# A change to a kernel

A Trainium2 kernel in Tile for eight cores. Each change is traced through the code before it is run; then its result is given, and at the end why.

## The inputs

From the reference program:

~~~python
D_MODEL = 1024
BATCH = 1
SEQ = 1024
DEPTH = 1
CHUNK = 64
HEAD_DIM = 64
SB_HEADS = 8
SB_WIDTH = SB_HEADS * HEAD_DIM
SW_Q_HEADS = 8
SW_KV_HEADS = 2
SW_GROUP = SW_Q_HEADS // SW_KV_HEADS
SW_WIDTH = SW_Q_HEADS * HEAD_DIM
SW_KV_WIDTH = SW_KV_HEADS * HEAD_DIM
WINDOW = 128
WINDOW_CHUNKS = WINDOW // CHUNK
Q_BLOCK = 128
N_BRANCH = 2
IN_WIDTH = 3 * SB_WIDTH + SW_WIDTH + 2 * SW_KV_WIDTH + N_BRANCH * D_MODEL
IN_SPLITS = (SB_WIDTH, 2 * SB_WIDTH, 3 * SB_WIDTH,
             3 * SB_WIDTH + SW_WIDTH,
             3 * SB_WIDTH + SW_WIDTH + SW_KV_WIDTH,
             3 * SB_WIDTH + SW_WIDTH + 2 * SW_KV_WIDTH,
             3 * SB_WIDTH + SW_WIDTH + 2 * SW_KV_WIDTH + D_MODEL)
PEER_HEADS = 8
PEER_NKEYS = 128
PEER_EXPERTS = PEER_NKEYS * PEER_NKEYS
PEER_QDIM = 256
PEER_HALF = PEER_QDIM // 2
PEER_TOPK = 16
PEER_BLOCK = 128
RMS_EPS = 1e-6
kernel_name = 'hybrid_sb_swa_peer_adaln_block'
_drawn_inputs = setup_float32
def setup_float32(seed: int = 0) -> dict:
    key = jax.random.key(0)
    ks = jax.random.split(key, 16)
    f32 = jnp.float32
    d = D_MODEL
    return {
        'x': jax.random.normal(ks[0], (BATCH, SEQ, d), f32),
        'c': jax.random.normal(ks[1], (BATCH, d), f32),
        'w_ada': jax.random.normal(ks[2], (DEPTH, d, 6 * d), f32) * d ** -0.5,
        'b_ada': jax.random.normal(ks[3], (DEPTH, 6 * d), f32) * 0.01,
        'norm1_g': 1.0 + 0.02 * jax.random.normal(ks[4], (DEPTH, d), f32),
        'w_in': jax.random.normal(ks[5], (DEPTH, d, IN_WIDTH), f32) * d ** -0.5,
        'sb_proj': jax.random.normal(ks[6], (DEPTH, SB_WIDTH, d), f32) * SB_WIDTH ** -0.5,
        'sw_proj': jax.random.normal(ks[7], (DEPTH, SW_WIDTH, d), f32) * SW_WIDTH ** -0.5,
        'sw_sinks': jax.random.normal(ks[8], (DEPTH, SW_Q_HEADS), f32),
        'w_out': jax.random.normal(ks[9], (DEPTH, d, d), f32) * d ** -0.5,
        'norm2_g': 1.0 + 0.02 * jax.random.normal(ks[10], (DEPTH, d), f32),
        'peer_wq': jax.random.normal(ks[11], (DEPTH, d, PEER_HEADS * PEER_QDIM), f32) * d ** -0.5,
        'peer_sub_keys': jax.random.normal(ks[12], (DEPTH, PEER_HEADS, 2, PEER_NKEYS, PEER_HALF), f32) * PEER_HALF ** -0.5,
        'peer_u': jax.random.normal(ks[13], (DEPTH, PEER_EXPERTS, d), f32) * d ** -0.5,
        'peer_v': jax.random.normal(ks[14], (DEPTH, PEER_EXPERTS, d), f32) * PEER_HEADS ** -0.5,
        'final_g': 1.0 + 0.02 * jax.random.normal(ks[15], (d,), f32),
    }
def setup_float32(seed=0):
    import zlib
    import numpy as np
    out = dict(_drawn_inputs(seed))
    spreads = {}
    factors = {'b_ada': 3.125,
     'norm1_g': 3.929,
     'sw_sinks': 187.392,
     'norm2_g': 10.487,
     'final_g': 22.541}
    for name, (base, spread) in spreads.items():
        noise = np.random.default_rng([zlib.crc32(name.encode()), seed]).standard_normal(out[name].shape)
        drawn = base * np.exp(spread * noise) if base else spread * noise
        out[name] = jnp.asarray(drawn.astype(out[name].dtype))
    for name, factor in factors.items():
        out[name] = (out[name] * factor).astype(out[name].dtype)
    return out
def setup_inputs():
    return {k: jnp.asarray(v).astype(jnp.bfloat16) for k, v in setup_float32(0).items()}
~~~

## The kernel

This version passes the check below.

~~~python
from concourse import mybir
import concourse.bass as bass
BF = mybir.dt.bfloat16
H = mybir.dt.float16
F = mybir.dt.float32
FR = mybir.dt.float32r
I32 = mybir.dt.int32
A = mybir.ActivationFunctionType
O = mybir.AluOpType
X = mybir.AxisListType.X
GROUPS = [list(range(8))]
NEG = -1.0e6
KB = 1024
CORES = ("core_a", "core_b", "hbm")
def input_shard_spec():
    return {
        "w_ada": (None, None, CORES),
        "b_ada": (None, CORES),
        "peer_u": (None, CORES, None),
        "peer_v": (None, CORES, None),
        "sw_sinks": (None, CORES),
    }
def kernel(tc, ins, outs):
    with tc.sbuf_pool(name="sb", bufs=1) as P, tc.psum_pool(name="ps", bufs=1) as PS:
        body(tc, ins, outs, P, PS)
def body(tc, ins, outs, P, PS, dbg=None, stop=None):
    nc = tc.nc
    v, s, g, pe = nc.vector, nc.scalar, nc.gpsimd, nc.tensor
    uid = [0]
    def T(shape, dt, kb, name):
        uid[0] += 1
        return P.tile(shape, dt, name=f"{name}_{uid[0]}", tag=f"{name}_{uid[0]}", offset=int(kb * KB))
    def PA(name, dt=F):
        return PS.tile([128, 1024], dt, name=name, tag="A", bufs=2)
    def PB(name, dt=F):
        return PS.tile([128, 512 if dt == F else 1024], dt, name=name, tag="B", bufs=2)
    def P1(name, tag, dt=F):
        return PS.tile([128, 512 if dt == F else 1024], dt, name=name, tag=tag, bufs=1)
    def exchange(out, in_, **kw):
        with tc.collective(replica_groups=GROUPS, shared_outs=[out], sems=1) as cc:
            (r,) = cc.sems
            inc = cc.remote_dma_broadcast_einops(out, in_, remote_sem=r, **kw)
            cc.wait_inc(r, inc, acquire=[out])
    ident = T([128, 128], BF, 168, "ident")
    identh = T([128, 128], H, 168.25, "identh")
    identf = T([128, 128], F, 168.5, "identf")
    sbmask = T([128, 128], BF, 169, "sbmask")
    swbias = T([128, 256], BF, 169.25, "swbias")
    iota_b = T([128, 128], BF, 169.75, "iota_b")
    modT = T([128, 8, 6], F, 170, "modT")
    smallv = T([128, 128], F, 170.25, "smallv")
    fg_b = T([128, 1024], BF, 170.75, "fg_b")
    g1_b = T([128, 1024], F, 172.75, "g1_b")
    E8 = T([8, 8, 128], FR, 176.75, "E8")
    x1 = T([128, 1024], F, 184.75, "x1")
    xown = T([128, 1024], BF, 188.75, "xown")
    nidx = T([128, 128], I32, 190.75, "nidx")
    payl = T([128, 50], I32, 191.25, "payl")
    gvec = T([128, 2, 8], F, 191.5, "gvec")
    pid = nc.sync.partition_id()
    kvh = pid // 4
    cvec = T([128, 8], BF, 166, "cvec")
    bada = T([1, 768], BF, 0, "bada")
    gb16 = T([8, 2, 128], BF, 1.5, "gb16")
    sink1 = T([128, 1], BF, 167.75, "sink1")
    wada = T([128, 8, 768], BF, 96, "wada")
    wb = T([128, 8, 640], BF, 128, "wb")
    nc.sync.dma_start(out=cvec[:], in_=ins["c"][0].rearrange("(p k) -> p k", k=8))
    nc.sync.dma_start(out=bada[:], in_=ins["b_ada"][:, :])
    wv = ins["w_ada"][0].rearrange("(p k) n -> p k n", k=8)
    for q in range(2):
        nc.sync.dma_start(out=wada[:, 4 * q:4 * q + 4, :], in_=wv[:, 4 * q:4 * q + 4, :])
    nc.sync.dma_start(out=gb16[:, 0, :], in_=ins["norm1_g"][0].rearrange("(k p) -> k p", p=128))
    nc.sync.dma_start(out=gb16[:, 1, :], in_=ins["norm2_g"][0].rearrange("(k p) -> k p", p=128))
    nc.sync.dma_start(out=sink1[:], in_=ins["sw_sinks"][0:1, 0:1].to_broadcast([128, 1]))
    wi = ins["w_in"][0].rearrange("(k p) n -> p k n", p=128)
    for hf in range(2):
        nc.sync.dma_start(out=xown[hf * 64:hf * 64 + 64, :], in_=ins["x"][0, bass.ds(pid * 64 + hf * 512, 64), :])
    cols = ((0, 64, pid * 64 + 1536), (64, 64, pid * 64), (128, 64, kvh * 64 + 2048), (192, 64, pid * 64 + 512),
            (256, 64, pid * 64 + 1024), (320, 64, kvh * 64 + 2176), (384, 128, pid * 128 + 2304), (512, 128, pid * 128 + 3328))
    for c0, n, src in cols[:4]:
        nc.sync.dma_start(out=wb[:, :, c0:c0 + n], in_=wi[:, :, bass.ds(src, n)])
    onesf = T([128, 128], F, 4, "onesf")
    zc = T([128, 128], F, 4.5, "zc")
    mf = T([128, 128], F, 5, "mf")
    iot = T([128, 128], F, 5.5, "iot")
    d0 = T([128, 256], F, 6, "d0")
    d1 = T([128, 256], F, 7, "d1")
    slopes = T([128, 8], F, 2.25, "slopes")
    slope = T([128, 1], F, 2.5, "slope")
    nhalf = smallv[:, 112:113]
    g.memset(nhalf, -0.5)
    g.memset(onesf[:], 1.0)
    g.affine_select(identf[:], onesf[:], pattern=[[-1, 128]], compare_op=O.is_equal, fill=0.0, base=0, channel_multiplier=1)
    v.tensor_copy(ident[:], identf[:])
    v.tensor_copy(identh[:], identf[:])
    g.memset(zc[:], 0.0)
    g.affine_select(mf[:], zc[:], pattern=[[-1, 128]], compare_op=O.is_gt, fill=NEG, base=0, channel_multiplier=1)
    v.tensor_copy(sbmask[:], mf[:])
    g.iota(iot[:], pattern=[[1, 128]], base=0, channel_multiplier=0, allow_small_or_imprecise_dtypes=True)
    v.tensor_copy(iota_b[:], iot[:])
    v.tensor_copy(E8[:], identf[0:8, 0:8].unsqueeze(2).to_broadcast([8, 8, 128]))
    for h in range(8):
        g.memset(slopes[:, h:h + 1], -8.0 * 2.0 ** (-(h + 1)))
    nc.sync.dma_start(out=slope[:], in_=slopes[:, bass.ds(pid, 1)])
    g.iota(nidx[:], pattern=[[1, 128]], base=0, channel_multiplier=0)
    off = 0
    for a in range(8):
        n = 16 // (a + 1)
        g.iota(payl[:, off:off + n], pattern=[[1, n]], base=16 * a, channel_multiplier=0)
        off += n
    g.iota(payl[:, 42:50], pattern=[[16, 8]], base=128, channel_multiplier=0)
    with tc.high_priority(offset=-300):
        g.iota(d0[:], pattern=[[-1, 256]], base=128, channel_multiplier=1, allow_small_or_imprecise_dtypes=True)
        v.tensor_scalar(d1[:], d0[:], -1.0, None, op0=O.mult)
        v.tensor_tensor(d0[:], d0[:], d1[:], O.max)
        v.tensor_scalar(d0[:], d0[:], slope[:, 0:1], None, op0=O.mult)
        v.memset(d0[0:64, 0:64], NEG)
        v.memset(d0[0:64, 192:256], NEG)
        v.memset(d0[64:128, 0:128], NEG)
        v.tensor_copy(swbias[:], d0[:])
    csf = T([128, 8], F, 166.25, "csf")
    csh = T([128, 8], H, 166.5, "csh")
    one1 = T([1, 1], H, 166.75, "one1")
    mymod = T([128, 6], F, 167, "mymod")
    s.activation(csf[:], cvec[:], A.Silu)
    v.tensor_copy(csh[:], csf[:])
    v.memset(one1[:], 1.0)
    ps_m = PB("ps_m")
    for j in range(6):
        for k in range(8):
            pe.matmul(ps_m[:, j:j + 1], wada[:, k, j * 128:(j + 1) * 128], csh[:, k:k + 1], start=(k == 0), stop=False)
        pe.matmul(ps_m[:, j:j + 1], bada[0:1, j * 128:(j + 1) * 128], one1[:], start=False, stop=True)
    v.tensor_copy(mymod[:], ps_m[:, 0:6])
    exchange(modT[:], mymod[:], repeat="R p j -> S p R j")
    mod = modT[:].rearrange("p r j -> p (r j)")
    ps_g = PB("ps_g", BF)
    for i in range(2):
        pe.transpose(ps_g[:, i * 8:i * 8 + 8], gb16[0:8, i, :], ident[0:8, 0:8])
    v.tensor_copy(gvec[:].rearrange("p a k -> p (a k)"), ps_g[:, 0:16])
    a1, a2 = smallv[:, 32:40], smallv[:, 40:48]
    v.scalar_tensor_tensor(a1, mod[:, 8:16], 1.0, gvec[:, 0, :], O.add, O.mult)
    v.scalar_tensor_tensor(a2, mod[:, 32:40], 1.0, gvec[:, 1, :], O.add, O.mult)
    ssc = smallv[:, 0:2]
    xn1 = T([128, 1024], H, 8, "xn1")
    hown = [T([128, 4, 128], H, 80 + n, "hown") for n in range(2)]
    hT = [T([128, 8, 4, 128], H, 112 + 8 * n, "hT") for n in range(2)]
    s.activation(xn1[:], xown[:], A.Square, scale=1.0 / 32.0, accum_out=ssc[:, 0:1])
    v.tensor_scalar(ssc[:, 1:2], ssc[:, 0:1], 1e-6, None, op0=O.add)
    g.tensor_tensor(ssc[:, 1:2], ssc[:, 1:2], nhalf, O.pow)
    v.tensor_scalar(xn1[:], xown[:], ssc[:, 1:2], None, op0=O.mult)
    pxs = [P1("pxa", "C", H), P1("pxb", "D", H)]
    for n in range(2):
        for k in range(4):
            b = n * 4 + k
            pe.transpose(pxs[k % 2][:, b * 128:(b + 1) * 128], xn1[:, b * 128:(b + 1) * 128], identh[:])
    for n in range(2):
        for k in range(4):
            b = n * 4 + k
            src = pxs[k % 2][:, b * 128:(b + 1) * 128]
            if k % 2 == 0:
                v.tensor_scalar(hown[n][:, k, :], src, a1[:, b:b + 1], mod[:, b:b + 1], op0=O.mult, op1=O.add)
            else:
                s.activation(hown[n][:, k, :], src, A.Identity, bias=mod[:, b:b + 1], scale=a1[:, b:b + 1])
    with tc.collective(replica_groups=GROUPS, shared_outs=[hT[0][:], hT[1][:]], sems=2) as cc:
        incs = [cc.remote_dma_broadcast_einops(hT[n][:], hown[n][:], remote_sem=cc.sems[n], repeat="R p k t -> S p R k t") for n in range(2)]
        for n in range(2):
            cc.wait_inc(cc.sems[n], incs[n], acquire=[hT[n][:]])
    E = mybir.EngineType
    ordered = dict(engines={E.PE, E.DVE, E.Activation, E.Pool})
    with tc.manual_schedule(engines={E.SP}):
        v.tensor_copy(wb[0:1, 0, 256:257], hown[1][0:1, 0, 0:1])
        for c0, n, src in cols[4:]:
            nc.sync.dma_start(out=wb[:, :, c0:c0 + n], in_=wi[:, :, bass.ds(src, n)])
        urs = []
        uv = ins["peer_u"][0].rearrange("(a p) d -> p a d", p=128)
        def uload(q):
            ur = T([128, 4, 1024], BF, (64, 72)[q % 2], "ur")
            if q < 2:
                g.tensor_copy(ur[0:1, 0, 0:1], hT[1][0:1, 0, 0, 0:1])
            nc.sync.dma_start(out=ur[:], in_=uv[:, 4 * q:4 * q + 4, :])
            urs.append(ur)
        uload(0)
        projs = [T([128, 4, 1024], BF, 138, "projs"), T([128, 4, 1024], BF, 176.75, "projs")]
        wo = T([128, 8, 1024], BF, 96, "wo")
        g.tensor_copy(projs[0][0:1, 0, 0:1], hT[1][0:1, 0, 0, 0:1])
        g.tensor_copy(wo[0:1, 0, 0:1], hT[1][0:1, 0, 0, 0:1])
        uload(1)
        for i, n in enumerate(("sb_proj", "sw_proj")):
            nc.sync.dma_start(out=projs[i][:], in_=ins[n][0].rearrange("(q p) n -> p q n", p=128))
        nc.sync.dma_start(out=wo[:], in_=ins["w_out"][0].rearrange("(k p) n -> p k n", p=128))
        nc.sync.dma_start(out=fg_b[:], in_=ins["final_g"][:].unsqueeze(0).to_broadcast([128, 1024]))
    row8 = T([8, 128], FR, 167.5, "row8")
    ps_t2 = PB("ps_t2")
    pe.transpose(ps_t2[0:8, 0:128], mod[:, 16:24], identf[:])
    v.tensor_copy(row8[:], ps_t2[0:8, 0:128])
    for n in range(2):
        ps_g1 = PB("ps_g1")
        for a in range(4):
            pe.matmul(ps_g1[:, a * 128:(a + 1) * 128], E8[:, 4 * n + a, :], row8[:], start=True, stop=True)
        s.mul(g1_b[:, n * 512:(n + 1) * 512], ps_g1[:], 0.5)
    qT = T([128, 1024], FR, 148, "qT")
    kT = [T([128, 1024], FR, 184.75, "kT"), T([128, 1024], FR, 152, "kT")]
    v.memset(kT[0][64:128, :].bitcast(F), 0.0)
    v.memset(kT[1][0:64, :].bitcast(F), 0.0)
    warm = smallv[:, 26:27]
    with tc.manual_schedule(**ordered):
        pps = {}
        for n in (0, 1):
            pp = PA("pp")
            for i in (1, 0):
                pps[i, n] = pp[:, i * 512:(i + 1) * 512]
        for m in range(2):
            for n in (0, 1):
                for i in (1, 0):
                    for k in range(4):
                        pe.matmul(pps[i, n].rearrange("p (a t) -> p a t", a=8), wb[:, 4 * m + k, i * 128:(i + 1) * 128],
                                  hT[m][:, :, k, 64 * n:64 * n + 64], start=(m == 0 and k == 0), stop=(m == 1 and k == 3))
        s.activation(warm, nhalf, A.Softplus)
        for n in (0, 1):
            ns = slice(n * 512, (n + 1) * 512)
            v.tensor_copy(kT[1][64:128, ns], pps[1, n][64:128])
            v.tensor_copy(kT[0][0:64, ns], pps[1, n][0:64])
            s.copy(qT[:, ns], pps[0, n])
    def zmm(j, tag="A"):
        z = PA("z") if tag == "A" else PB("z")
        W = 128 * (j + 1)
        for n in range((W + 511) // 512):
            c0, c1 = n * 512, min(W, n * 512 + 512)
            pe.matmul(z[:, c0:c1], qT[:, j * 128:(j + 1) * 128], kT[1][:, c0:c1], start=True, stop=True, skip_group_check=True)
            if c1 == W:
                pe.matmul(z[:, W - 128:W], ident[:], sbmask[:], start=False, stop=True, skip_group_check=True)
        return z, W
    sinkc = smallv[:, 48:49]
    v.tensor_copy(sinkc, sink1[:])
    mx, nm, den, es = smallv[:, 56:64], smallv[:, 64:72], smallv[:, 72:80], smallv[:, 80:88]
    pw = T([128, 8, 256], H, 0, "pw")
    pT = T([128, 8, 256], H, 4, "pT")
    vt = T([128, 8, 128], H, 156, "vt")
    gss = [T([128, 8, 2, 64], H, 158 + 2 * n, "gs") for n in range(2)]
    grs = [T([128, 8, 2, 64], H, 162 + 2 * n, "gr") for n in range(2)]
    UT = T([128, 16, 8, 128], BF, 32, "UT")
    Ls, zs, ats, scs = {}, {}, {}, {}
    def first(j):
        off = 8 * KB + 512 * sum(range(j + 2, 9))
        z, W = zmm(j)
        Ls[j] = T([128, W], F, off / KB, "L")
        s.activation(Ls[j][:], z[:, 0:W], A.Softplus, scale=0.125)
    def scan(j):
        L = Ls[j]
        v.tensor_tensor_scan(L[:, ::-1], L[:, ::-1], L[:, ::-1], 0.0, O.add, O.max)
    def second(j):
        zs[j] = zmm(j, "A" if j > 3 else "B")
    def wsub(j):
        z, W = zs[j]
        L = Ls[j]
        v.scalar_tensor_tensor(L[:], z[:, 0:W], 0.125, L[:], O.mult, O.subtract)
    def expw(j):
        ats[j] = T([128, 128 * (j + 1)], H, (28.25, 27.75, 27, 26, 26.25, 24.75, 23, 21)[j], "at")
        s.activation(ats[j][:], Ls[j][:], A.Exp)
    pvs = {}
    def values(hf, tag="D"):
        pv = P1("pv", tag)
        for m in range(2):
            for k in range(4):
                pe.matmul(pv[:].rearrange("p (a t) -> p a t", a=8), wb[:, 4 * m + k, 256:384], hT[m][:, :, k, 64 * hf:64 * hf + 64], start=(m == 0 and k == 0), stop=(m == 1 and k == 3))
        vT = T([128, 512], H, 95, "vT")
        s.copy(vT[:], pv[:])
        return vT
    def vturn(hf, vT, tag="D"):
        pv = P1("pv2", tag, H)
        for a in range(4):
            pe.transpose(pv[:, a * 128:(a + 1) * 128], vT[:, a * 128:(a + 1) * 128], identh[:])
        v.tensor_copy(vt[:, 4 * hf:4 * hf + 4, :].rearrange("p a d -> p (a d)"), pv[:, 0:512])
    def window(q):
        scw = P1("scw", "DC"[q % 2])
        sv = scw[:].rearrange("p (a n) -> p a n", n=256)
        scs[q] = sv
        for b in range(2):
            a = 2 * q + b
            qb = qT[:, a * 128:(a + 1) * 128]
            if a == 0:
                pe.matmul(sv[:, b, 0:128], qb, kT[0][:, 0:128], start=True, stop=True, skip_group_check=True)
                pe.matmul(sv[:, b, 128:256], qb, kT[0][:, 0:128], start=False, stop=True, skip_group_check=True)
            else:
                pe.matmul(sv[:, b, :], qb, kT[0][:, (a - 1) * 128:(a + 1) * 128], start=(b == 0), stop=True, skip_group_check=True)
            pe.matmul(sv[:, b, :], ident[:], swbias[:], start=False, stop=True, skip_group_check=True)
    def wmax(q):
        sv = scs[q]
        if q == 0:
            v.memset(sv[:, 0, 0:128], 8 * NEG)
        hs = slice(2 * q, 2 * q + 2)
        v.tensor_reduce(mx[:, hs], sv[:, :, :], X, O.max)
        v.tensor_scalar(mx[:, hs], mx[:, hs], 0.125, sinkc, op0=O.mult, op1=O.max)
        v.tensor_scalar(nm[:, hs], mx[:, hs], -1.0, None, op0=O.mult)
    def wexp(q):
        for b in range(2):
            a = 2 * q + b
            s.activation(pw[:, a, :], scs[q][:, b, :], A.Exp, bias=nm[:, a:a + 1], scale=0.125, accum_out=den[:, a:a + 1])
    def wnorm(hf):
        hs = slice(hf * 4, hf * 4 + 4)
        s.activation(es[:, hs], nm[:, hs], A.Exp, bias=sinkc, scale=1.0)
        v.tensor_tensor(den[:, hs], den[:, hs], es[:, hs], O.add)
        v.reciprocal(den[:, hs], den[:, hs])
        for a in range(hf * 4, hf * 4 + 4):
            (g if hf else v).tensor_scalar(pw[:, a, :], pw[:, a, :], den[:, a:a + 1], None, op0=O.mult)
    def wturn(hf):
        pt2 = PB("pt2", H)
        for b in range(8):
            pe.transpose(pt2[:, b * 128:(b + 1) * 128], pw[:, hf * 4 + b // 2, (b % 2) * 128:(b % 2 + 1) * 128], identh[:])
        v.tensor_copy(pT[:, hf * 4:hf * 4 + 4, :].rearrange("p a n -> p (a n)"), pt2[:])
    def turn(j):
        W = 128 * (j + 1)
        pt = PB("pt", H)
        for i in range(j + 1):
            pe.transpose(pt[:, i * 128:(i + 1) * 128], ats[j][:, i * 128:(i + 1) * 128], identh[:])
        atT = T([128, W], H, (30.75, 30.25, 29.5, 28.5, 9.5, 8, 29.5, 27.5)[j], "atT")
        (v.tensor_copy if j % 2 else s.copy)(atT[:, 0:W], pt[:, 0:W])
        return atT
    def outs_sb(j, atT, py):
        for i in range(j + 1):
            pe.matmul(py[0:64, (j % 4) * 128:(j % 4 + 1) * 128], vt[:, i, 0:64], atT[:, i * 128:(i + 1) * 128], start=(i == 0), stop=(i == j))
    def outs_sw(hf, py):
        for a in range(hf * 4, hf * 4 + 4):
            o = py[64:128, (a % 4) * 128:(a % 4 + 1) * 128]
            if a > 0:
                pe.matmul(o, vt[:, a - 1, 64:128], pT[:, a, 0:128], start=True, stop=False)
            pe.matmul(o, vt[:, a, 64:128], pT[:, a, 128:256], start=(a == 0), stop=True)
    def gates(i):
        n, j = i // 2, i % 2
        pv = PB("pvg")
        for m in range(2):
            for k in range(4):
                pe.matmul(pv[:].rearrange("p (a t) -> p a t", a=8), wb[:, 4 * m + k, 384 + 128 * j:512 + 128 * j],
                          hT[m][:, :, k, 64 * n:64 * n + 64], start=(m == 0 and k == 0), stop=(m == 1 and k == 3))
        return pv
    def gates2(i, pv):
        n, j = i // 2, i % 2
        s.activation(gss[n][:, :, j, :], pv[:].rearrange("p (a t) -> p a t", a=8), A.Tanh, scale=0.5)
    def uturn(i, tag="C"):
        pu = PB("pu", BF) if tag == "B" else P1("pu", tag, BF)
        for k in range(8):
            pe.transpose(pu[:, k * 128:(k + 1) * 128], urs[i // 4][:, i % 4, k * 128:(k + 1) * 128], ident[:])
        dst = UT[:, i, :, :].rearrange("p k e -> p (k e)")
        if i % 5 in (0, 2, 4):
            v.tensor_copy(dst, pu[:])
        else:
            s.copy(dst, pu[:])
    wqs = [T([128, 8, 1024], BF, 64, "wq"), T([128, 8, 1024], BF, 96, "wq")]
    wqv = ins["peer_wq"][0].rearrange("(k p) n -> p k n", p=128)
    h2h = T([128, 2, 8, 64], H, 146, "h2h")
    evs = [T([128, 8, 8, 64], H, 80, "every"), T([128, 8, 8, 64], H, 128, "every")]
    gS = [T([128, 16, 512], H, 112, "gS"), T([128, 16, 512], H, 80, "gS")]
    ss2 = smallv[:, 88:92]
    def ysend(hf, py):
        yT = T([128, 512], H, 95, "yT")
        s.copy(yT[:], py[:])
        ybuf = T([128, 8, 64], H, 166, "ybuf")
        exchange(ybuf[:], yT[:].rearrange("p (a t) -> p a t", t=64), rearrange="R p S t -> S p R t")
        return ybuf
    def merge(hf, ybuf):
        ys = T([128, 2, 4, 64], H, 167, "ys")
        for i in range(2):
            yv = ybuf[64 * i:64 * i + 64].rearrange("p (q b) t -> p b q t", b=2)
            v.tensor_copy(ys[0:64, i], yv[:, 0])
            v.tensor_copy(ys[64:128, i], yv[:, 1])
        psm = PA("psm")
        for i in range(2):
            for r in range(8):
                for q in range(4):
                    pe.matmul(psm[:, i * 512 + r * 64:i * 512 + r * 64 + 64], projs[i][:, q, r * 128:(r + 1) * 128], ys[:, i, q, :], start=(q == 0), stop=(q == 3))
        mm = [T([128, 8, 64], F, 88 + 2 * i, "mm") for i in range(2)]
        mT = T([128, 8, 64], H, 92, "mT")
        for i in range(2):
            v.scalar_tensor_tensor(mm[i][:], grs[hf][:, :, i, :], 1.0, psm[:, i * 512:(i + 1) * 512].rearrange("p (r t) -> p r t", r=8), O.add, O.mult)
        v.tensor_tensor(mT[:], mm[0][:], mm[1][:], O.add)
        return mT
    def project(hf, mT):
        hs = slice(hf * 64, hf * 64 + 64)
        xn2 = T([128, 1024], H, 93, "xn2")
        for n in range(2):
            cs = slice(n * 512, n * 512 + 512)
            po = PB("pso")
            for k in range(8):
                pe.matmul(po[hs, :], mT[:, k, :], wo[:, k, cs], start=(k == 0), stop=(k == 7))
            v.tensor_tensor(x1[hs, cs], po[hs, :], g1_b[hs, cs], O.mult)
            v.tensor_tensor(x1[hs, cs], x1[hs, cs], xown[hs, cs], O.add)
            s.activation(xn2[hs, cs], x1[hs, cs], A.Square, scale=1.0 / 32.0, accum_out=ss2[hs, n:n + 1])
        return xn2
    def norm2(hf, xn2):
        hs = slice(hf * 64, hf * 64 + 64)
        rs = ss2[hs, 3:4]
        v.tensor_scalar(rs, ss2[hs, 0:1], ss2[hs, 1:2], 1e-6, op0=O.add, op1=O.add)
        g.tensor_tensor(rs, rs, smallv[hs, 112:113], O.pow)
        v.tensor_scalar(xn2[hs, 0:512], x1[hs, 0:512], rs, None, op0=O.mult)
        s.activation(xn2[hs, 512:1024], x1[hs, 512:1024], A.Copy, scale=rs)
    def h2turn(hf, xn2, tags="CD"):
        hs = slice(hf * 64, hf * 64 + 64)
        phs = [P1("ph", tags[0], H), P1("ph", tags[1], H)] if tags != "BB" else [PB("ph", H), PB("ph", H)]
        for k in range(8):
            pe.transpose(phs[k % 2][:, k * 64:(k + 1) * 64], xn2[hs, k * 128:(k + 1) * 128], identh[hs, hs])
        for k in range(8):
            src = phs[k % 2][:, k * 64:(k + 1) * 64]
            if k % 2 == 0:
                v.tensor_scalar(h2h[:, hf, k, :], src, a2[:, k:k + 1], mod[:, 24 + k:25 + k], op0=O.mult, op1=O.add)
            else:
                s.activation(h2h[:, hf, k, :], src, A.Identity, bias=mod[:, 24 + k:25 + k], scale=a2[:, k:k + 1])
        exchange(evs[hf][:], h2h[:, hf], repeat="R p k t -> S p R k t")
    def speer(hf, e):
        pS = PA("pS")
        for b in range(2):
            o = pS[:, b * 512:(b + 1) * 512].rearrange("p (r t) -> p r t", r=8)
            for k in range(8):
                pe.matmul(o, UT[:, e + b, k, :], evs[hf][:, :, k, :], start=(k == 0), stop=(k == 7))
        s.activation(gS[hf][:, e:e + 2, :].rearrange("p e t -> p (e t)"), pS[:], A.Gelu)
    def wqload(q, dep):
        w = wqs[q // 2][:, :, (q % 2) * 512:(q % 2 + 1) * 512]
        g.tensor_copy(w[0:1, 0, 0:1], dep)
        nc.sync.dma_start(out=w, in_=wqv[:, :, q * 512:(q + 1) * 512])
    h = {}
    with tc.manual_schedule(engines={E.PE, E.DVE, E.Activation, E.Pool, E.SP}):
        first(3)
        first(2)
        scan(3)
        first(1)
        scan(2)
        first(0)
        scan(1)
        vT = values(0)
        scan(0)
        vturn(0, vT)
        window(1)
        first(7)
        second(3)
        wsub(3)
        wmax(1)
        first(6)
        second(2)
        wsub(2)
        window(0)
        first(5)
        second(1)
        wsub(1)
        wmax(0)
        first(4)
        second(0)
        wsub(0)
        expw(3)
        expw(2)
        g0 = gates(0)
        expw(1)
        expw(0)
        scan(7)
        wexp(1)
        wexp(0)
        h[3] = turn(3)
        gates2(0, g0)
        h[2] = turn(2)
        wnorm(0)
        g1 = gates(1)
        h[1] = turn(1)
        scan(6)
        h[0] = turn(0)
        py = P1("py", "D")
        outs_sb(3, h[3], py)
        outs_sb(2, h[2], py)
        wturn(0)
        gates2(1, g1)
        outs_sb(1, h[1], py)
        outs_sb(0, h[0], py)
        outs_sw(0, py)
        ybuf0 = ysend(0, py)
        exchange(grs[0][:], gss[0][:], rearrange="R p S j t -> S p R j t")
        window(3)
        scan(5)
        second(7)
        uturn(0, "B")
        wmax(3)
        scan(4)
        wsub(7)
        expw(7)
        vT = values(1)
        second(6)
        wexp(3)
        wsub(6)
        vturn(1, vT)
        expw(6)
        uturn(1)
        window(2)
        second(5)
        uturn(2)
        wsub(5)
        expw(5)
        wmax(2)
        wexp(2)
        h[7] = turn(7)
        second(4)
        wsub(4)
        expw(4)
        g2 = gates(2)
        wnorm(1)
        h[6] = turn(6)
        gates2(2, g2)
        g3 = gates(3)
        uturn(3)
        gates2(3, g3)
        mT = merge(0, ybuf0)
        for q in (2, 3):
            if q == 2:
                g.tensor_copy(urs[0][0:1, 0, 0:1], ybuf0[0:1, 0, 0:1])
            uload(q)
        h[5] = turn(5)
        xn2 = project(0, mT)
        uturn(4)
        h[4] = turn(4)
        norm2(0, xn2)
        uturn(5)
        wturn(1)
        h2turn(0, xn2, "BB")
        py = P1("py", "D")
        outs_sb(7, h[7], py)
        outs_sb(6, h[6], py)
        outs_sb(5, h[5], py)
        outs_sb(4, h[4], py)
        outs_sw(1, py)
        ybuf1 = ysend(1, py)
        exchange(grs[1][:], gss[1][:], rearrange="R p S j t -> S p R j t")
        for i in range(6, 16):
            uturn(i, "CBDB"[i % 4])
        for q in range(2):
            wqload(q, evs[0][0:1, 0, 0, 0:1])
        kraw = T([128, 16, 128], BF, 24, "kraw")
        nc.sync.dma_start(out=kraw[:], in_=ins["peer_sub_keys"][0].rearrange("h q n c -> n (h q) c"))
        for e in (0, 2):
            speer(0, e)
        mT = merge(1, ybuf1)
        speer(0, 4)
        xn2 = project(1, mT)
        for q in (2, 3):
            wqload(q, xn2[64:65, 0:1])
        speer(0, 6)
        norm2(1, xn2)
        speer(0, 8)
        h2turn(1, xn2)
        keyT = T([128, 16, 128], FR, 148, "keyT")
        for q in range(2):
            pk = P1("pk", "CD"[q], BF)
            for i in range(8):
                pe.transpose(pk[:, i * 128:(i + 1) * 128], kraw[:, q * 8 + i, :], ident[:])
            s.copy(keyT[:, q * 8:q * 8 + 8, :].rearrange("p a b -> p (a b)"), pk[:])
    for e in (10, 12, 14):
        speer(0, e)
    if stop == "x1":
        for n_, t_ in (("d_x1", x1), ("d_q", qT), ("d_k", kT), ("d_gr", gr), ("d_yb", ybuf)):
            dbg(n_, t_)
        return
    qf = T([128, 16, 128], FR, 4, "qf")
    sc = T([128, 16, 128], F, 12, "sc")
    sci = sc[:].bitcast(I32)
    sc2 = T([128, 16, 128], F, 20, "sc2")
    tv = T([128, 8, 2, 16], F, 28, "tv")
    tvf = tv[:].rearrange("p h q a -> p (h q) a")
    for q in range(4):
        pq = PB("pq")
        for i in range(4):
            hp = q * 4 + i
            for k in range(8):
                pe.matmul(pq[:, i * 128:(i + 1) * 128].rearrange("p (f t) -> p f t", f=2), wqs[hp // 8][:, k, (hp % 8) * 128:(hp % 8 + 1) * 128], h2h[:, :, k, :], start=(k == 0), stop=(k == 7))
        s.copy(qf[:, q * 4:q * 4 + 4, :].rearrange("p a b -> p (a b)"), pq[:])
        psc = P1("psc", "CD"[q % 2])
        for i in range(4):
            hp = q * 4 + i
            pe.matmul(psc[:, i * 128:(i + 1) * 128], qf[:, hp, :], keyT[:, hp, :], start=True, stop=True)
        v.scalar_tensor_tensor(
            sci[:, q * 4:q * 4 + 4, :], psc[:].bitcast(I32).rearrange("p (a b) -> p a b", a=4), -128,
            nidx[:].unsqueeze(1).to_broadcast([128, 4, 128]), O.bitwise_and, O.bitwise_or)
        for hp in range(q * 4, q * 4 + 4):
            v.max(tvf[:, hp, 0:8], sc[:, hp, :])
            v.match_replace(sc2[:, hp, :], tvf[:, hp, 0:8], sc[:, hp, :], -1e30)
            v.max(tvf[:, hp, 8:16], sc2[:, hp, :])
    ii = T([128, 256], I32, 29, "ii")
    idxf = T([128, 8, 2, 16], F, 30, "idxf")
    v.tensor_single_scalar(ii[:], tv[:].bitcast(I32).rearrange("p h q a -> p (h q a)"), 127, O.bitwise_and)
    v.tensor_copy(idxf[:].rearrange("p h q a -> p (h q a)"), ii[:])
    cand = T([128, 8, 50], F, 4, "cand")
    cand2 = T([128, 8, 50], F, 5.75, "cand2")
    off = 0
    for a in range(8):
        n = 16 // (a + 1)
        v.tensor_tensor(cand[:, :, off:off + n], tv[:, :, 0, a:a + 1].to_broadcast([128, 8, n]), tv[:, :, 1, 0:n], O.add)
        off += n
    v.tensor_tensor(cand[:, :, 42:50], tv[:, :, 0, 8:16], tv[:, :, 1, 0:1].to_broadcast([128, 8, 8]), O.add)
    candi = cand[:].bitcast(I32)
    v.scalar_tensor_tensor(candi, candi, -256, payl[:].unsqueeze(1).to_broadcast([128, 8, 50]), O.bitwise_and, O.bitwise_or)
    bv = T([128, 8, 16], F, 7.5, "bv")
    for h in range(8):
        v.max(bv[:, h, 0:8], cand[:, h, :])
        v.match_replace(cand2[:, h, :], bv[:, h, 0:8], cand[:, h, :], -1e30)
        v.max(bv[:, h, 8:16], cand2[:, h, :])
    ex = T([128, 8, 16], F, 8, "ex")
    gd = smallv[:, 96:104]
    v.tensor_tensor(ex[:], bv[:], bv[:, :, 0:1].to_broadcast([128, 8, 16]), O.subtract)
    s.activation(ex[:], ex[:], A.Exp)
    v.tensor_reduce(gd, ex[:], X, O.add)
    v.reciprocal(gd, gd)
    ijg = T([128, 3, 128], F, 10.5, "ijg")
    v.tensor_tensor(ijg[:, 2, :].rearrange("p (h k) -> p h k", h=8), ex[:], gd.unsqueeze(2).to_broadcast([128, 8, 16]), O.mult)
    bi = T([128, 2, 128], I32, 8.5, "bi")
    rk = T([128, 2, 128], F, 9.5, "rk")
    bvi = bv[:].bitcast(I32).rearrange("p h k -> p (h k)")
    v.tensor_single_scalar(bi[:, 0, :], bvi, 0xF0, O.bitwise_and)
    v.tensor_single_scalar(bi[:, 1, :], bvi, 0x0F, O.bitwise_and)
    v.tensor_copy(rk[:], bi[:])
    sel = T([128, 16, 128], BF, 12, "sel")
    for w in range(2):
        rv = rk[:, w, :].rearrange("p (h k) -> p h k", h=8)
        for a in range(16):
            v.scalar_tensor_tensor(
                sel[:, a, :].rearrange("p (h k) -> p h k", h=8), rv, float(16 * a if w == 0 else a),
                idxf[:, :, w, a:a + 1].to_broadcast([128, 8, 16]), O.is_equal, O.mult)
        v.tensor_tensor(sel[:, 0:8, :], sel[:, 0:8, :], sel[:, 8:16, :], O.add)
        v.tensor_tensor(sel[:, 0:4, :], sel[:, 0:4, :], sel[:, 4:8, :], O.add)
        v.tensor_tensor(sel[:, 0:2, :], sel[:, 0:2, :], sel[:, 2:4, :], O.add)
        v.tensor_tensor(ijg[:, w, :], sel[:, 0, :], sel[:, 1, :], O.add)
    ijgT = T([128, 3, 128], F, 166, "ijgT")
    pij = PB("pij")
    for w in range(3):
        pe.transpose(pij[:, w * 128:(w + 1) * 128], ijg[:, w, :], identf[:])
    v.tensor_copy(ijgT[:].rearrange("p a b -> p (a b)"), pij[:, 0:384])
    Vs = [T([128, 8, 1024], BF, 64, "V"), T([128, 8, 1024], BF, 96, "V")]
    vv = ins["peer_v"][0].rearrange("(a p) d -> p a d", p=128)
    for q in range(4):
        nc.sync.dma_start(out=Vs[q // 2][:, (q % 2) * 4:(q % 2) * 4 + 4, :], in_=vv[:, q * 4:q * 4 + 4, :])
    grecv = [T([128, 8, 16, 64], H, 144, "grecv"), T([128, 8, 16, 64], H, 128, "grecv")]
    for hf in range(2):
        gsend = T([128, 8, 16, 64], H, 16 * hf, "gsend")
        gsv = gsend[:].rearrange("p s i t -> p (s i) t")
        for tg in range(16):
            oa = T([128, 4, 128], H, 160 + 1 * (tg % 3), "oa")
            ob = T([128, 4, 128], H, 163 + 1 * (tg % 3), "ob")
            for u in range(4):
                t = hf * 64 + tg * 4 + u
                v.tensor_scalar(oa[:, u, :], iota_b[:], ijgT[:, 0, t:t + 1], ijgT[:, 2, t:t + 1], op0=O.is_equal, op1=O.mult)
                (g if u % 2 else v).tensor_scalar(ob[:, u, :], iota_b[:], ijgT[:, 1, t:t + 1], None, op0=O.is_equal)
            pg = PB("pg1")
            for u in range(4):
                pe.matmul(pg[:, u * 128:(u + 1) * 128], ob[:, u, :], oa[:, u, :], start=True, stop=True)
            dst = gsv[:, :, tg * 4:tg * 4 + 4].rearrange("p n t -> p t n")
            s.copy(dst, pg[:].rearrange("p (t n) -> p t n", t=4))
        if hf == 0:
            exchange(grecv[0][:], gsend[:], rearrange="R p S i t -> S p R i t")
    for e in range(0, 16, 2):
        speer(1, e)
    exchange(grecv[1][:], gsend[:], rearrange="R p S i t -> S p R i t")
    ov = outs[0][0].rearrange("(h r t) d -> h t r d", r=8, h=2)
    def weigh(hf):
        for e in range(16):
            w = gS[hf][:, e, :].rearrange("p (r t) -> p r t", r=8)
            v.tensor_tensor(w, w, grecv[hf][:, :, e, :], O.mult)
    x2s = [T([128, 1024], F, 160, "x2")] * 2
    ofs = [T([128, 1024], BF, 164, "of")] * 2
    xgs = [T([128, 1024], F, 32, "xg")] * 2
    s3 = smallv[:, 104:112]
    oalls = [T([128, 8, 1024], BF, 40, "oall")] * 2
    def produce(hf, gq):
        ysend = T([128, 8, 2, 64], H, 8 * hf + 2 * gq, "ysend")
        yr = T([128, 8, 2, 64], H, 16 + 8 * hf + 2 * gq, "yr")
        for b in range(2):
            dt = 2 * gq + b
            pV = P1("pV", "CD"[b])
            for e in range(16):
                pe.matmul(pV[:], Vs[e // 8][:, e % 8, dt * 128:(dt + 1) * 128], gS[hf][:, e, :], start=(e == 0), stop=(e == 15))
            dst = ysend[:, :, b, :]
            src = pV[:].rearrange("p (r t) -> p r t", r=8)
            if b == 0:
                v.tensor_scalar(dst, src, mod[:, 40 + dt:41 + dt], None, op0=O.mult)
            else:
                s.activation(dst, src, A.Copy, scale=mod[:, 40 + dt:41 + dt])
        exchange(yr[:], ysend[:], rearrange="R p S k t -> S p R k t")
        return yr
    def consume(hf, gq, yr):
        hs = slice(hf * 64, hf * 64 + 64)
        cs = slice(gq * 256, (gq + 1) * 256)
        x2, of, xg, oall = x2s[hf], ofs[hf], xgs[hf], oalls[hf]
        for w in (4, 2, 1):
            v.tensor_tensor(yr[:, 0:w], yr[:, 0:w], yr[:, w:2 * w], O.add)
        po = PB("po", H)
        for b in range(2):
            pe.transpose(po[hs, b * 128:(b + 1) * 128], yr[:, 0, b, :], identh[:])
        v.tensor_tensor(x2[hs, cs], po[hs, 0:256], x1[hs, cs], O.add)
        s.activation(of[hs, cs], x2[hs, cs], A.Square, scale=1.0 / 32.0, accum_out=s3[hs, gq:gq + 1])
        v.tensor_tensor(xg[hs, cs], x2[hs, cs], fg_b[hs, cs], O.mult)
        if gq == 3:
            v.tensor_reduce(s3[hs, 4:5], s3[hs, 0:4], X, O.add)
            v.tensor_scalar(s3[hs, 4:5], s3[hs, 4:5], 1e-6, None, op0=O.add)
            g.tensor_tensor(s3[hs, 4:5], s3[hs, 4:5], smallv[hs, 112:113], O.pow)
            v.tensor_scalar(of[hs, 0:640], xg[hs, 0:640], s3[hs, 4:5], None, op0=O.mult)
            s.activation(of[hs, 640:1024], xg[hs, 640:1024], A.Copy, scale=s3[hs, 4:5])
            exchange(oall[hs], of[hs, :], repeat="R p n -> S p R n")
            nc.sync.dma_start(out=ov[hf], in_=oall[hs])
    weigh(0)
    with tc.manual_schedule(**ordered):
        held = None
        for hf in range(2):
            for gq in range(4):
                yr = produce(hf, gq)
                if held is not None:
                    consume(*held)
                else:
                    weigh(1)
                held = (hf, gq, yr)
        consume(*held)
~~~

## The check

Each version is built for the chip and then run in the instruction-level simulator with its race detector on. The run must end, and the outputs must be finite and agree with the reference within bounds. A version can fail by a data race, a semaphore race, a deadlock, NaN or inf, wrong values, a read of memory that it has not written, or a refusal by the build. The simulator fills memory that was never written with NaN and refuses most reads of bytes that still belong to an earlier tile. Tile gives a tile its slot at its first write; tiles of one tag take their slots in the order in which the code first writes them, while other ready work may be reordered; a deadlock over slots is found when the kernel is built.

## Change 1, to the kernel above

~~~diff
--- before.py
+++ after.py
@@ -259,16 +259,16 @@
         ats[j] = T([128, 128 * (j + 1)], H, (28.25, 27.75, 27, 26, 26.25, 24.75, 23, 21)[j], "at")
         s.activation(ats[j][:], Ls[j][:], A.Exp)
     pvs = {}
-    def values(hf, tag="D"):
-        pv = P1("pv", tag)
+    def values(hf):
+        pv = PA("pv")[:, 0:512]
         for m in range(2):
             for k in range(4):
-                pe.matmul(pv[:].rearrange("p (a t) -> p a t", a=8), wb[:, 4 * m + k, 256:384], hT[m][:, :, k, 64 * hf:64 * hf + 64], start=(m == 0 and k == 0), stop=(m == 1 and k == 3))
+                pe.matmul(pv.rearrange("p (a t) -> p a t", a=8), wb[:, 4 * m + k, 256:384], hT[m][:, :, k, 64 * hf:64 * hf + 64], start=(m == 0 and k == 0), stop=(m == 1 and k == 3))
         vT = T([128, 512], H, 95, "vT")
-        s.copy(vT[:], pv[:])
+        s.copy(vT[:], pv)
         return vT
-    def vturn(hf, vT, tag="D"):
-        pv = P1("pv2", tag, H)
+    def vturn(hf, vT):
+        pv = PB("pv2", H)
         for a in range(4):
             pe.transpose(pv[:, a * 128:(a + 1) * 128], vT[:, a * 128:(a + 1) * 128], identh[:])
         v.tensor_copy(vt[:, 4 * hf:4 * hf + 4, :].rearrange("p a d -> p (a d)"), pv[:, 0:512])
@@ -315,7 +315,7 @@
         for i in range(j + 1):
             pe.transpose(pt[:, i * 128:(i + 1) * 128], ats[j][:, i * 128:(i + 1) * 128], identh[:])
         atT = T([128, W], H, (30.75, 30.25, 29.5, 28.5, 9.5, 8, 29.5, 27.5)[j], "atT")
-        (v.tensor_copy if j % 2 else s.copy)(atT[:, 0:W], pt[:, 0:W])
+        (v.tensor_copy if j < 4 or j % 2 else s.copy)(atT[:, 0:W], pt[:, 0:W])
         return atT
     def outs_sb(j, atT, py):
         for i in range(j + 1):
@@ -328,21 +328,21 @@
             pe.matmul(o, vt[:, a, 64:128], pT[:, a, 128:256], start=(a == 0), stop=True)
     def gates(i):
         n, j = i // 2, i % 2
-        pv = PB("pvg")
+        pv = PA("pvg")[:, 0:512]
         for m in range(2):
             for k in range(4):
-                pe.matmul(pv[:].rearrange("p (a t) -> p a t", a=8), wb[:, 4 * m + k, 384 + 128 * j:512 + 128 * j],
+                pe.matmul(pv.rearrange("p (a t) -> p a t", a=8), wb[:, 4 * m + k, 384 + 128 * j:512 + 128 * j],
                           hT[m][:, :, k, 64 * n:64 * n + 64], start=(m == 0 and k == 0), stop=(m == 1 and k == 3))
         return pv
     def gates2(i, pv):
         n, j = i // 2, i % 2
-        s.activation(gss[n][:, :, j, :], pv[:].rearrange("p (a t) -> p a t", a=8), A.Tanh, scale=0.5)
-    def uturn(i, tag="C"):
+        s.activation(gss[n][:, :, j, :], pv.rearrange("p (a t) -> p a t", a=8), A.Tanh, scale=0.5)
+    def uturn(i, tag="C", eng=None):
         pu = PB("pu", BF) if tag == "B" else P1("pu", tag, BF)
         for k in range(8):
             pe.transpose(pu[:, k * 128:(k + 1) * 128], urs[i // 4][:, i % 4, k * 128:(k + 1) * 128], ident[:])
         dst = UT[:, i, :, :].rearrange("p k e -> p (k e)")
-        if i % 5 in (0, 2, 4):
+        if (eng or ("v" if i % 5 in (0, 2, 4) else "s")) == "v":
             v.tensor_copy(dst, pu[:])
         else:
             s.copy(dst, pu[:])
@@ -356,7 +356,11 @@
         yT = T([128, 512], H, 95, "yT")
         s.copy(yT[:], py[:])
         ybuf = T([128, 8, 64], H, 166, "ybuf")
-        exchange(ybuf[:], yT[:].rearrange("p (a t) -> p a t", t=64), rearrange="R p S t -> S p R t")
+        with tc.collective(replica_groups=GROUPS, shared_outs=[ybuf[:], grs[hf][:]], sems=2) as cc:
+            i0 = cc.remote_dma_broadcast_einops(ybuf[:], yT[:].rearrange("p (a t) -> p a t", t=64), remote_sem=cc.sems[0], rearrange="R p S t -> S p R t")
+            i1 = cc.remote_dma_broadcast_einops(grs[hf][:], gss[hf][:], remote_sem=cc.sems[1], rearrange="R p S j t -> S p R j t")
+            cc.wait_inc(cc.sems[0], i0, acquire=[ybuf[:]])
+            cc.wait_inc(cc.sems[1], i1, acquire=[grs[hf][:]])
         return ybuf
     def merge(hf, ybuf):
         ys = T([128, 2, 4, 64], H, 167, "ys")
@@ -426,106 +430,104 @@
         scan(2)
         first(0)
         scan(1)
-        vT = values(0)
-        scan(0)
-        vturn(0, vT)
         window(1)
         first(7)
+        scan(0)
+        wmax(1)
         second(3)
+        first(6)
         wsub(3)
-        wmax(1)
-        first(6)
+        window(0)
         second(2)
+        first(5)
         wsub(2)
-        window(0)
-        first(5)
+        wmax(0)
         second(1)
+        first(4)
         wsub(1)
-        wmax(0)
-        first(4)
         second(0)
         wsub(0)
+        vT = values(0)
+        wexp(1)
+        wexp(0)
         expw(3)
         expw(2)
         g0 = gates(0)
         expw(1)
         expw(0)
         scan(7)
-        wexp(1)
-        wexp(0)
+        vturn(0, vT)
+        wnorm(0)
         h[3] = turn(3)
+        h[2] = turn(2)
+        h[1] = turn(1)
+        h[0] = turn(0)
         gates2(0, g0)
-        h[2] = turn(2)
-        wnorm(0)
+        wturn(0)
         g1 = gates(1)
-        h[1] = turn(1)
-        scan(6)
-        h[0] = turn(0)
         py = P1("py", "D")
         outs_sb(3, h[3], py)
         outs_sb(2, h[2], py)
-        wturn(0)
-        gates2(1, g1)
         outs_sb(1, h[1], py)
         outs_sb(0, h[0], py)
         outs_sw(0, py)
+        gates2(1, g1)
         ybuf0 = ysend(0, py)
-        exchange(grs[0][:], gss[0][:], rearrange="R p S j t -> S p R j t")
+        uturn(0, "C", "s")
+        scan(6)
+        second(7)
+        uturn(1, "B", "s")
         window(3)
+        wsub(7)
+        uturn(2, "B", "s")
+        vT = values(1)
         scan(5)
-        second(7)
-        uturn(0, "B")
+        second(6)
         wmax(3)
+        wsub(6)
+        expw(7)
+        wexp(3)
+        expw(6)
+        vturn(1, vT)
+        uturn(3, "B", "s")
+        mT = merge(0, ybuf0)
+        uload(2)
+        h[7] = turn(7)
+        xn2 = project(0, mT)
         scan(4)
-        wsub(7)
-        expw(7)
-        vT = values(1)
-        second(6)
-        wexp(3)
-        wsub(6)
-        vturn(1, vT)
-        expw(6)
-        uturn(1)
+        second(5)
         window(2)
-        second(5)
-        uturn(2)
         wsub(5)
         expw(5)
+        norm2(0, xn2)
         wmax(2)
-        wexp(2)
-        h[7] = turn(7)
         second(4)
+        h2turn(0, xn2, "BB")
         wsub(4)
         expw(4)
+        wexp(2)
+        h[6] = turn(6)
+        wnorm(1)
         g2 = gates(2)
-        wnorm(1)
-        h[6] = turn(6)
+        h[5] = turn(5)
+        g3 = gates(3)
         gates2(2, g2)
-        g3 = gates(3)
-        uturn(3)
-        gates2(3, g3)
-        mT = merge(0, ybuf0)
-        for q in (2, 3):
-            if q == 2:
-                g.tensor_copy(urs[0][0:1, 0, 0:1], ybuf0[0:1, 0, 0:1])
-            uload(q)
-        h[5] = turn(5)
-        xn2 = project(0, mT)
         uturn(4)
         h[4] = turn(4)
-        norm2(0, xn2)
+        gates2(3, g3)
         uturn(5)
-        wturn(1)
-        h2turn(0, xn2, "BB")
         py = P1("py", "D")
         outs_sb(7, h[7], py)
         outs_sb(6, h[6], py)
         outs_sb(5, h[5], py)
         outs_sb(4, h[4], py)
+        uturn(6)
+        wturn(1)
+        uturn(7, "B")
         outs_sw(1, py)
+        uload(3)
         ybuf1 = ysend(1, py)
-        exchange(grs[1][:], gss[1][:], rearrange="R p S j t -> S p R j t")
-        for i in range(6, 16):
+        for i in range(8, 16):
             uturn(i, "CBDB"[i % 4])
         for q in range(2):
             wqload(q, evs[0][0:1, 0, 0, 0:1])
@@ -538,9 +540,8 @@
         xn2 = project(1, mT)
         for q in (2, 3):
             wqload(q, xn2[64:65, 0:1])
+        norm2(1, xn2)
         speer(0, 6)
-        norm2(1, xn2)
-        speer(0, 8)
         h2turn(1, xn2)
         keyT = T([128, 16, 128], FR, 148, "keyT")
         for q in range(2):
@@ -548,8 +549,6 @@
             for i in range(8):
                 pe.transpose(pk[:, i * 128:(i + 1) * 128], kraw[:, q * 8 + i, :], ident[:])
             s.copy(keyT[:, q * 8:q * 8 + 8, :].rearrange("p a b -> p (a b)"), pk[:])
-    for e in (10, 12, 14):
-        speer(0, e)
     if stop == "x1":
         for n_, t_ in (("d_x1", x1), ("d_q", qT), ("d_k", kT), ("d_gr", gr), ("d_yb", ybuf)):
             dbg(n_, t_)
~~~

### Trace

1. Hunks in order.
 - `values`/`vturn`: `pv` moves from tag D to half a tag A tile; `pv2` moves from D to B.
 - `turn`: j < 4 always evacuates on VectorE.
 - `gates`/`gates2`: `pvg` moves from B to A. `uturn` gains `eng`.
 - `ysend`: one collective with two semaphores now sends `ybuf` and `grs[hf]`.
 - The long manual schedule is reordered. The dependency copy before `uload(2)` goes, and `uload(2)`, `uload(3)` and the standalone `grs` exchanges move.
 - In the last two hunks, `norm2(1, xn2)` moves ahead of `speer(0, 6)`, `speer(0, 8)` is removed, and so is `for e in (10, 12, 14): speer(0, e)`. These touch `gS[0]`, tag A and `evs[0]`.

2. PSUM shape. Tag A is 1024 fp32, 4 KiB, two banks, twice: 4 banks. B is 2, C is 1, D is 1, so 8 in all, unchanged. `PA("pv")[:, 0:512]` is exactly one 2 KiB bank, and the Trainium skill's PSUM page bounds a matmul output at one bank. `PB("pv2", H)` is 1024 fp16, one bank. All are legal for a matmul, a transpose and a ScalarE read.

3. Can tag A deadlock under the fixed order? After `first(4)`, `values(0)` takes a slot X and its `s.copy` frees it. `gates(0)` takes the other, Y, whose earlier z was read by `Softplus` already. `gates(1)` takes X. `second(7)` takes Y after `gates2(0)`. `values(1)` takes X after `gates2(1)`. `second(6)` takes Y after `wsub(7)`, which is earlier in the list. `merge(0)` takes X after the `vT` copy. `second(5)` takes Y after `wsub(6)`. `second(4)` takes X after the `psm` reads. `gates(2)` takes Y after `wsub(5)`, and `gates(3)` takes X after `wsub(4)`. Every release precedes the next claim.

4. Tag B. `second(3)`, `second(2)`, then `second(1)` after `wsub(3)`, `second(0)` after `wsub(2)`; `pv2` follows `wsub(1)`, and `turn(3)` follows `wsub(0)`. Each `pt` is copied in the same call. `wturn`, `uturn(...,"B")`, `project` and `h2turn(...,"BB")` each evacuate before returning. No tile is held beyond its pair.

5. Tags C and D. `window(1)` holds C until `wexp(1)`, `window(0)` holds D until `wexp(0)`; both precede `py` on D. `uturn(0, "C", "s")` and then `window(3)` take C. `window(2)` takes D after `ysend(0)` has read `py`, and `wexp(2)` precedes the second `py`. `uturn(4)` takes C after `wexp(3)`. This closes.

6. Does `ysend(0)` send gates that are unwritten? `grs[0]` needs `gss[0]` for j = 0 and 1. `gates2(0, g0)` and `gates2(1, g1)` both stand before `ysend(0, py)`. `gates2(2)` and `gates2(3)` stand before `ysend(1, py)`. Each transfer has its own semaphore, `cc.sems[0]` or `cc.sems[1]`, with its own `wait_inc` and `acquire`, in the form that the `hT` collective uses. No wait can be met by the other's increments.

7. SBUF reuse by `at`/`atT`. `at[7]` covers 21 to 23 KiB, the old `L[3]`, dead after `expw(3)`. `at[6]` covers 23 to 24.75, over `L[2]` and part of `L[1]`, both dead. `at[5]`, 24.75 to 26.25, touches `at[3]` at 26, already turned. `atT[7]`, 27.5 to 29.5, touches `at[2]`, `at[1]`, `at[0]` and `atT[3]`, all last read by `turn` or `outs_sb(0..3)` earlier. `atT[5]` at 8 and `atT[4]` at 9.5 lie in `L[7]`, dead after `expw(7)`. Closed in list order.

8. Does `uload(2)` overwrite blocks before they are transposed? It reuses 64 KiB, the `urs[0]` bytes. Blocks 0 to 3 are read by `uturn(0)` to `uturn(3)`, all before it. `uload(3)` reuses 72 KiB, and `uturn(4)` to `uturn(7)` precede it. The remaining `range(8, 16)` completes indices 0 to 15. The removed one-element `g.tensor_copy` delayed the DMA until `ybuf0`; the tile dependencies on the old `ur` remain.

9. `vt` halves: `vturn(0)` precedes `outs_sb(3)`, and `vturn(1)` precedes `outs_sb(7)`. `pT` halves: `wturn(0)` precedes `outs_sw(0)`, and `wturn(1)` precedes `outs_sw(1)`. Both are in place.

10. Who fills `gS[0]`? `speer(hf, e)` writes `gS[hf][:, e:e + 2, :]`. The surviving calls with `hf` = 0 are e = 0, 2 from the loop, then 4 and 6. They write indices 0 to 7. Previously 8, 10, 12 and 14 followed. Could these calls have been moved elsewhere? No added line in any hunk contains `speer`. The later loop `for e in range(0, 16, 2): speer(1, e)` writes `gS[1]` only. Thus `gS[0][:, 8:16, :]` has no writer.

11. Who reads it? `weigh(0)` runs `for e in range(16)`, with `w = gS[hf][:, e, :]` as input and output of `v.tensor_tensor(w, w, grecv[hf][:, :, e, :], O.mult)`. Trips e = 0 and e = 7 read Gelu results. Trip e = 8 reads bytes 8 × 512 × 2 = 8192 onward in `gS[0]`, that is 120 KiB to 121 KiB of the partition; trip e = 15 ends at 128 KiB. Those bytes formerly held `hT[1]`, placed at 120 KiB with 8 KiB. The last bytes written there belong to that other tile, not to `gS[0]`. The read is therefore of bytes never written under this tile.

12. Is anything else likely to come first? `evs[0]`, `h2h` and the `keyT` chain keep their writers; `norm2(1)` before `speer(0, 6)` only reorders independent work on the same `xn2`. The product would later enter `produce(0, gq)` matmuls for e = 8 to 15, so even tolerated contents would corrupt the PEER output.

13. Weighing: the slots, the merged collective and the tile reuse close. The missing four `speer` calls are certain on every schedule, and the first access they affect is the e = 8 trip of `weigh(0)`. The forecast is a refused read of bytes that still belong to the earlier tile; wrong values or NaN would only follow if that read were let through.

Verdict before the run: it reads memory that it has not written, or goes out of bounds (chance of passing: 3 in 100).

### Result

The version read memory that it had not written, or went out of bounds.

~~~text
concourse.bass_interp.WorkerFailure: Worker process crashed during simulation: 1 (exit code 1), 2 (exit code 1), 3 (exit code 1), 5 (exit code 1), 6 (exit code 1), 7 (exit code 1)
Worker 1 raised RuntimeError: Attempt to read data for sbuf tensor gS_62_394 (id: 67) accessed memory that's potentially conflicting with
- hT_39_263 (line 32, id: 44)
(The other workers' errors are in this exception's `raised`, and on stderr.)
~~~

## Trying a fix

Steps 10 and 11 found this: `gS_62` is `gS[0]`, and `hT_39` is `hT[1]`, whose 120 to 128 KiB hold blocks 8 to 15. The removed calls e = 8, 10, 12 and 14 must return, before `weigh(0)` and while `evs[0]` is still live.

~~~diff
--- before.py
+++ after.py
@@ -543,4 +543,5 @@
         norm2(1, xn2)
         speer(0, 6)
+        speer(0, 8)
         h2turn(1, xn2)
         keyT = T([128, 16, 128], FR, 148, "keyT")
@@ -550,4 +551,6 @@
                 pe.transpose(pk[:, i * 128:(i + 1) * 128], kraw[:, q * 8 + i, :], ident[:])
             s.copy(keyT[:, q * 8:q * 8 + 8, :].rearrange("p a b -> p (a b)"), pk[:])
+    for e in (10, 12, 14):
+        speer(0, e)
     if stop == "x1":
         for n_, t_ in (("d_x1", x1), ("d_q", qT), ("d_k", kT), ("d_gr", gr), ("d_yb", ybuf)):
~~~

Eight calls with e = 0 to 14 now write all 16 blocks of `gS[0]`, and the new order around `norm2(1, xn2)` stays. Each added `pS` takes a tag A slot that its own Gelu frees. `UT` is complete by then, and `evs[0]` at 80 KiB is reused only by the later `gS[1]`. No space is added. The remaining risk is a fault of the reordering or of the merged collective that the crash hid; the slot and reuse counts found none. Chance of passing: 87 in 100.

The patched version passed the check.

The run confirms that all 16 indices of `gS[0]` are written before `weigh(0)`; the patched version was not run on a chip. The patch cures the fault by doing the lost computation again. It gives up the removal of `speer(0, 8)` and of the e = 10, 12, 14 loop, and keeps `norm2(1, xn2)` ahead of `speer(0, 6)`, the rest of the new order and the merged collective. No run tested those hunks one by one.

## Why change 1 failed

The rule comes from the check: the simulator refuses most reads of bytes that still belong to an earlier tile. Before the change the removed calls wrote indices 8 to 15 of `gS[0]`, and each such write had to wait for the earlier tile's last use of its bytes.

The result on a chip would be wrong too (not run): by the code, old `hT[1]` values would replace the Gelu results of half this core's experts for tokens of half 0, in the matmuls of `produce(0, gq)`.

The trace in hindsight. The forecast was right. Steps 10 and 11 decided it, and both hold: the search for writers of `gS[0]` stopped at index 7, and the e = 8 trip was placed on bytes of `hT[1]`. Step 12 is loosely worded: `speer(0, 6)` does not touch `xn2`, which is why `norm2(1, xn2)` may stand before it. The patched version keeps nearly all of the reordered schedule and the merged collective of `ysend`, so its pass bears out, in the simulator, the slot claims, transfers and reuse that steps 3 to 9 closed. The trace named no second fault, and the run showed none.

To carry over. When a change moves or removes calls that each fill a slice of a tile, list the slices still written over all remaining calls and compare them with the full range its later readers loop over, noting which earlier tile owned the gap's bytes.
